# A change to a kernel

A Trainium2 kernel in raw Bass. Each change is traced through the code before it is run; then its result is given, and at the end why.

## The inputs

From the reference program:

~~~python
D_MODEL = 1024
BATCH = 1
SEQ = 256
DEPTH = 2
HEAD_DIM = 64
EPS = 1e-6
DA_HEADS = 4
DA_QK = HEAD_DIM
DA_V = 2 * HEAD_DIM
DA_WIDTH = DA_HEADS * DA_V
Q_BLOCK = 128
ROPE_THETA = 500000.0
ROT_DIM = HEAD_DIM // 4
SC_WIDTH = 256
SC_GROUPS = 4
CONV_W = 3
GLA_HEADS = 4
GLA_DK = 32
GLA_DV = 64
GLA_KW = GLA_HEADS * GLA_DK
GLA_VW = GLA_HEADS * GLA_DV
GLA_GATE_RANK = 16
GLA_GATE_TEMP = 16.0
GLA_CHUNK = 64
MIX_WIDTH = DA_WIDTH + SC_WIDTH + GLA_VW
IN_SIZES = (DA_HEADS * 2 * DA_QK, DA_HEADS * 2 * DA_QK, DA_WIDTH,
            SC_WIDTH, SC_WIDTH, SC_WIDTH,
            GLA_KW, GLA_KW, GLA_VW, GLA_VW, GLA_GATE_RANK)
IN_WIDTH = 3088
PEER_HEADS = 8
PEER_NKEYS = 128
PEER_EXPERTS = PEER_NKEYS * PEER_NKEYS
PEER_HALF = 128
PEER_QDIM = 2 * PEER_HALF
PEER_TOPK = 16
PEER_TOKEN_BLOCK = 128
GRID_W = 64
CTX_LEN = 256
N_MOD = 6
NORM_EPS = 1e-6
LN_EPS = 1e-5
A_WIDTH = 3 * D_MODEL // 4
A_HEAD_DIM = 64
A_HEADS = A_WIDTH // A_HEAD_DIM
A_RANK_W = 64
A_RANK_A = 64
def setup_inputs(seed=0):
    out = dict(first_inputs(seed))
    for name, value in second_inputs(seed + 1).items():
        if name != "x":
            out[name + "_2"] = value
    return out
def setup_inputs(seed=0):
    import zlib
    import numpy as np
    out = dict(_drawn_inputs(seed))
    spreads = {}
    factors = {'diff_norm': 2.687,
     'gla_norm': 3.771,
     'norm_ffn': 3.918,
     'l0_norm1_2': 4.778,
     'l0_w2_2': 7.631,
     'l0_a0_2': 4.387,
     'l0_lnx_g_2': 29.627,
     'l0_lnx_b_2': 29.146,
     'l0_norm2_2': 12.306,
     'l1_mod_b_2': 3.251,
     'l1_norm1_2': 8.0,
     'l1_q_norm_2': 8.0,
     'l1_k_norm_2': 8.0,
     'l1_dw_b_2': 64.0,
     'l1_cn_g_2': 64.0,
     'l1_cn_b_2': 64.0,
     'l1_norm2_2': 35.703,
     'norm_f_2': 7.949}
    for name, (base, spread) in spreads.items():
        noise = np.random.default_rng([zlib.crc32(name.encode()), seed]).standard_normal(out[name].shape)
        drawn = base * np.exp(spread * noise) if base else spread * noise
        out[name] = jnp.asarray(drawn.astype(out[name].dtype))
    for name, factor in factors.items():
        out[name] = (out[name] * factor).astype(out[name].dtype)
    return out
~~~

## The kernel

This version passes the check below. Parts that the changes do not touch are left out, as marked.

~~~python
from contextlib import ExitStack, contextmanager
from itertools import accumulate, chain
import numpy as np
import concourse.bass as bass
from concourse import mybir
F32 = mybir.dt.float32
U32 = mybir.dt.uint32
I32 = mybir.dt.int32
ALU = mybir.AluOpType
ACT = mybir.ActivationFunctionType
AX_X = mybir.AxisListType.X
P = 128
D = 1024
# ... lines 14 to 21 left out
PK_H, PK_KEYS, PK_TOP = 8, 128, 16
SLOTS = PK_H * PK_TOP
# ... lines 24 to 45 left out
    row, col = p[:, None] % CH, np.arange(CH)[None, :]
    upper, upper_eq = row < col, row <= col
    out["chunk_masks"] = np.concatenate([upper, upper_eq] * 2, axis=1)
    out["chunk_half"] = row // 16 == col // 16
    out["chunk_lower"] = (row > col) & (row // 16 == col // 16)
    out["chunk_eye"] = row == col
    out["chunk_of"] = p[:, None] // CH == np.arange(P // CH)[None, :]
    out["eye64"] = (p[:, None] % 64 == np.arange(64)[None, :])
    out["mean256"] = np.full((P, P), 1.0 / 256)
    pos = np.arange(SEQ)
    inv2 = f(10000.0) ** (-np.arange(0, 32, 2, dtype=f) / f(32))
    ang2 = np.stack([(pos // 64).astype(f)[:, None] * inv2, (pos % 64).astype(f)[:, None] * inv2], axis=1)
    for name, fn in (("axial_cos", np.cos), ("axial_sin", np.sin)):
        out[name] = fn(ang2.astype(np.float64)).reshape(2, P, 32).transpose(1, 0, 2).reshape(P, 64)
    out["reset"] = np.broadcast_to(np.arange(512) % CH != 0, (P, 512))
    n = np.arange(SEQ, dtype=np.float64)
    ang = 2 * np.pi * ((n[:, None] * n[None, :]) % SEQ) / SEQ
    out["dft_t_cos"] = (np.cos(ang) / 16).reshape(2, P, SEQ).transpose(1, 0, 2).reshape(P, -1)
    out["dft_t_sin"] = (np.sin(ang) / 16).reshape(2, P, SEQ).transpose(1, 0, 2).reshape(P, -1)
    c = p % 64
    angc = 2 * np.pi * ((c[:, None] * c[None, :]) % 64) / 64
    same = p[:, None] // 64 == p[None, :] // 64
    out["dft_c_cos"] = np.where(same, np.cos(angc) / 8, 0)
    out["dft_c_nsin"] = np.where(same, -np.sin(angc) / 8, 0)
    return {k: np.ascontiguousarray(v, dtype=f) for k, v in out.items()}
def layer_constants():
    rows = []
    for i in range(2):
        lam = 0.8 - 0.6 * np.exp(-0.3 * i)
        rows.append([lam, 1.0 - lam, i * EXPERTS])
    return np.ascontiguousarray(np.broadcast_to(np.array(rows, np.float32)[:, None, :], (2, P, 3)))
_n = [0]
@contextmanager
def stage(nc, *signals):
    _n[0] += 1
    with ExitStack() as s:
        sems = [s.enter_context(nc.semaphore(f"s{_n[0]}_{name}")) for name in signals]
        with nc.Block(f"stage{_n[0]}_{signals[0]}", no_gpsimd_drain=True) as block:
            yield (block, *sems)
        nums = sorted(x.num for x in sems)
        starts = [n for n in nums if n - 1 not in nums]
        for a in starts:
            nc.sync.sem_clear(range(a, min(n + 1 for n in nums if n >= a and n + 1 not in nums)))
        nc.all_engine_barrier(sem_only=True)
def linker(engine, sem):
    count = [0]
    def link(ins):
        count[0] += 1
        ins.then_inc(sem, 1)
        engine.wait_ge(sem, count[0])
    return link
def view(ap, *dims, off=0):
    return bass.AP(ap.tensor, ap.offset + off, [list(ap.ap[0])] + [list(d) for d in dims])
def bcast_row(row, n):
    return row.partition_broadcast(n)
class Core:
    def __init__(self, ps, tiles):
        self.ps = ps
        self.ident = tiles["ident"]
        self.ones64 = tiles["ones64"]
        self.headsel = tiles["headsel"]
        self.iota16 = tiles["iota16"]
        self.iota128 = tiles["iota128"]
        self.inv_freq = tiles["inv_freq"]
        self.chunk_masks = tiles["chunk_masks"]
        self.chunk_lower = tiles["chunk_lower"]
        self.chunk_half = tiles["chunk_half"]
        self.chunk_eye = tiles["chunk_eye"]
        self.chunk_of = tiles["chunk_of"]
        self.eye64 = tiles["eye64"]
        self.mean256 = tiles["mean256"]
        self.axial_cos = tiles["axial_cos"]
        self.axial_sin = tiles["axial_sin"]
        self.causal = self.reset = self.dft_t_cos = self.dft_t_sin = self.dft_c_cos = self.dft_c_nsin = None
MIXER_CONSTS = ("causal", "reset", "dft_t_cos", "dft_t_sin", "dft_c_cos", "dft_c_nsin")
def load_consts(nc, ctx, consts, names):
    tiles = {name: ctx.enter_context(nc.sbuf_tensor(f"c_{name}{_n[0]}", [P, consts[name].shape[1]], F32)) for name in names}
    with stage(nc, "consts_in") as (block, consts_in):
        @block.sync
        def _(sp):
            for name in names:
                sp.dma_start(tiles[name][:], consts[name]).then_inc(consts_in, 16)
            sp.wait_ge(consts_in, 16 * len(names))
# ... lines 129 to 136 stand in the diff
        G = s.enter_context(nc.sbuf_tensor(f"G{_n[0]}", [P, D], F32))
        MR = [[s.enter_context(nc.sbuf_tensor(f"MR{_n[0]}_{n}{m}", [P, D], F32)) for m in range(2)] for n in range(len(mods))]
        junk = s.enter_context(nc.sbuf_tensor(f"nj{_n[0]}", [P, D], F32))
        st = s.enter_context(nc.sbuf_tensor(f"st{_n[0]}", [P, 4, T], F32))
        with stage(nc, "gain_in", "early_in", "squares", "mean_sq", "root", "act_step", "dve_step", "normed", "turned", "turned_out") as (
                block, gain_in, early_in, squares, mean_sq, root, act_step, dve_step, normed, turned, turned_out):
            @block.sync
            def _(sp):
                sp.dma_start(G[:], bcast_row(gain, P)).then_inc(gain_in, 16)
                for n, rows in enumerate(mods):
                    for m in range(2):
                        sp.dma_start(MR[n][m][:], bcast_row(rows[m], P)).then_inc(gain_in, 16)
                for to, src in early:
                    sp.dma_start(to, src).then_inc(early_in, 16)
                if early:
                    sp.wait_ge(early_in, 16 * len(early))
            @block.scalar
            def _(act):
                link = linker(act, act_step)
                for t in range(T):
                    link(act.activation(junk[:], X[:, t, :], ACT.Square, accum_out=st[:, 0, t:t + 1]))
                act.sem_inc(squares, 1)
                act.wait_ge(mean_sq, 1)
                act.activation(st[:, 2, :], st[:, 1, :], ACT.Sqrt).then_inc(root, 1)
                if HT is not None:
                    for t in range(T):
                        for half in range(2):
                            act.wait_ge(turned, 2 * t + half + 1)
                            act.copy(HT[:, 4 * half:4 * half + 4, t * P:(t + 1) * P],
                                     c.ps[2 * t + half][:].rearrange("p (a b) -> p a b", a=4)).then_inc(turned_out, 1)
            @block.vector
            def _(dve):
                link = linker(dve, dve_step)
                dve.wait_ge(gain_in, 16 + 32 * len(mods))
                for n in range(len(mods)):
                    link(dve.scalar_tensor_tensor(MR[n][0][:], MR[n][0][:], 1.0, G[:], ALU.add, ALU.mult))
                dve.wait_ge(squares, 1)
                dve.tensor_scalar(st[:, 1, :], st[:, 0, :], 1.0 / D, EPS, ALU.mult, ALU.add).then_inc(mean_sq, 1)
                dve.wait_ge(root, 1)
                link(dve.reciprocal(st[:, 3, :], st[:, 2, :]))
                for t in range(T):
                    if mods:
                        link(dve.scalar_tensor_tensor(H[:, t, :], X[:, t, :], st[:, 3, t:t + 1],
                                                      MR[t // per][0][:], ALU.mult, ALU.mult))
                        dve.tensor_tensor(H[:, t, :], H[:, t, :], MR[t // per][1][:], ALU.add).then_inc(normed, 1)
                    else:
                        dve.scalar_tensor_tensor(H[:, t, :], X[:, t, :], st[:, 3, t:t + 1], G[:],
                                                 ALU.mult, ALU.mult).then_inc(normed, 1)
            @block.tensor
            def _(pe):
                if HT is None:
                    return
                for t in range(T):
                    pe.wait_ge(normed, t + 1)
                    for k in range(KT):
                        ins = pe.transpose(c.ps[2 * t + k // 4][:, (k % 4) * P:(k % 4 + 1) * P],
                                           H[:, t, k * P:(k + 1) * P], c.ident[:])
                        if k % 4 == 3:
                            ins.then_inc(turned, 1)
def load_all(sp, load, w_in, pairs, n_chunks, first):
    if first is not None:
        sp.sem_inc(w_in[0], 16)
    else:
        load(sp, 0, 0)
    if pairs:
        load(sp, 0, 1)
    if pairs > 1:
        with sp.Fori(1, pairs) as i:
            load(sp, i, 0)
            load(sp, i, 1)
    if pairs and n_chunks % 2:
        load(sp, pairs, 0)
def linear_stage(nc, c, W, n_chunks, width, lhs, T, put, rows=P, gate=None, first=None):
    kt = W.shape[1]
    pairs = n_chunks // 2
    nb = 2 if pairs else 1
    with ExitStack() as s:
        wb = [first if b == 0 and first is not None else s.enter_context(nc.sbuf_tensor(f"wb{_n[0]}_{b}", [P, kt, width], F32))
              for b in range(nb)]
        tmp = s.enter_context(nc.sbuf_tensor(f"gated{_n[0]}", [P, width], F32)) if gate else None
# ... lines 217 to 270 left out
def linear_t_stage(nc, c, W, n_chunks, blocks, HT, tokens, put, first=None):
# ... lines 272 to 274 left out
    with ExitStack() as s:
        wb = [first if b == 0 and first is not None else s.enter_context(nc.sbuf_tensor(f"wt{_n[0]}_{b}", [P, kt, width], F32))
# ... lines 277 to 352 left out
def in_order(*programs):
    heads = [[next(program, None), program] for program in programs]
    while any(tick is not None for tick, _ in heads):
        head = min((h for h in heads if h[0] is not None), key=lambda h: h[0])
# ... lines 357 to 359 left out
class Shares:
    def __init__(self, every):
# ... lines 362 to 365 left out
        self.vector_upto = [m + 1 - n for m, n in enumerate(self.tensor_upto)]
# ... lines 367 to 369 left out
class PeerRoom:
    def __init__(self, nc, scope, per_head, beside=None):
        def sb(name, n, dt=F32):
            return scope.enter_context(nc.sbuf_tensor(f"{name}{_n[0]}", [P, n], dt))
        self.nk = PK_H if per_head else 1
        self.slots = RING if beside is None else beside.ring
        ring = sb("ring", self.slots * D)
        self.ring = ring[:].rearrange("p (n d) -> p n d", d=D)
        self.operands = sb("operands", OPERANDS)[:] if beside is None else beside.region[:, 0:OPERANDS]
        self.lists = sb("lists", LISTS)[:]
        self.search_i = sb("search_i", 3 * PK_H * PK_TOP + 2 * SLOTS, U32)
        n = KT * PK_CHUNK * P
        if beside is None:
            self.pieces = [((2 * i, 2 * i + 2), ring[:, i * n:(i + 1) * n]) for i in range(4)]
            self.heads_before = {i: i // 2 + 2 for i in range(0, 16, 4)}
        else:
            self.pieces = [((0, 2), ring[:, 0:n]), ((2, 4), ring[:, n:2 * n]), ((4, 6), beside.region[:, OPERANDS:OPERANDS + n]),
                           ((6, 7), ring[:, 2 * n:2 * n + n // 2]), ((7, 8), beside.inputs[:, 0:n // 2])]
# ... lines 388 to 402 left out
def peer_early(nc, scope, w_q, keys, per_head, beside=None):
    room = PeerRoom(nc, scope, per_head, beside)
# ... lines 405 to 411 left out
def peer(nc, c, X, H, w_q, room, per_head, u, v, base, gate_row=None, beside=None):
    T = 2
    nk, ring, raw, HT, slots_n = room.nk, room.ring, room.raw, room.HT, room.slots
    shares = Shares(2 if beside is None else 3)
    with ExitStack() as s:
        def sb(name, shape, dt=F32):
            return s.enter_context(nc.sbuf_tensor(f"{name}{_n[0]}", shape, dt))
        QT = room.operand(2 * PK_H * T * P).rearrange("p (n t) -> p n t", n=2 * PK_H)
        KY = room.operand(2 * nk * P)
        sc = room.list_of(2 * PK_H * P)
        sc2 = room.list_of(2 * PK_H * P)
        top = room.list_of(2 * PK_H * PK_TOP).rearrange("p (n k) -> p n k", k=PK_TOP)
        top_f = room.list_of(2 * PK_H * PK_TOP).rearrange("p (n k) -> p n k", k=PK_TOP)
        best = room.list_of(PK_H * PK_TOP).rearrange("p (n k) -> p n k", k=PK_TOP)
        part_f = room.list_of(2 * SLOTS).rearrange("p (m n) -> p m n", m=2)
        row = room.list_of(SLOTS)
        top_i = room.search_i[:, 0:2 * PK_H * PK_TOP].rearrange("p (n k) -> p n k", k=PK_TOP)
        best_i = room.search_i[:, 2 * PK_H * PK_TOP:3 * PK_H * PK_TOP]
        part_i = room.search_i[:, 3 * PK_H * PK_TOP:].rearrange("p (m n) -> p m n", m=2)
        shift = sb("shift", [P, T, PK_H, PK_TOP])
        esum = sb("esum", [P, 2, PK_H])
# ... lines 433 to 442 left out
        names = [f"w_in{n}" for n in range(1, PIECES)] + [f"landed{k}" for k in range(slots_n)]
        others = () if beside is None else beside.SIGNALS
        with stage(nc, "keys_turned", "keys_out", "projected", "queries_out", "scored", "scores_out", "step", "shifted",
                   "exped", "decoded", "used", "tensor_used", "diag_ready", "gelu_done", "weighed", "sums_out",
                   *names, *others) as (
                block, keys_turned, keys_out, projected, queries_out, scored, scores_out, step, shifted,
                exped, decoded, used, tensor_used, diag_ready, gelu_done, weighed, sums_out, *sems):
            w_in, landed = (None, *sems[0:PIECES - 1]), sems[PIECES - 1:PIECES - 1 + slots_n]
            if beside is not None:
                beside.begin(sems[PIECES - 1 + slots_n:], projected, queries_out, scored, scores_out)
            ROWS = 2 * T * SLOTS
            LAST = shares.tensor_rows[-1] % SLOTS
            def tensor(pe):
# ... lines 456 to 460 left out
                def project(h):
# ... lines 462 to 465 left out
                    if h >= 4:
                        pe.wait_ge(queries_out, h - 3)
# ... lines 468 to 474 left out
                def score(p):
                    t, first, last = PARTS[p]
                    pe.wait_ge(queries_out, last)
# ... lines 478 to 495 left out
                for k, m in enumerate(shares.tensor_rows):
# ... lines 497 to 501 left out
                    pe.wait_ge(landed[m % slots_n], 16 * (m // slots_n + 1))
                    for half in range(2):
                        ins = pe.matmul(c.ps[SUM_BANKS[half]][:], diag[:, k % DIAGS, :],
                                        ring[:, m % slots_n, half * HALF_D:(half + 1) * HALF_D], start=(n == 1), stop=(n == LAST))
                    ins.then_inc(tensor_used, 1)
            def scalar(act):
                def queries(*heads):
                    for h in heads:
                        act.wait_ge(projected, h + 1)
                        act.copy(QT[:, 2 * h:2 * h + 2, :].rearrange("p a b -> p (a b)"), c.ps[h % 4][:]).then_inc(queries_out, 1)
                def scores(p):
# ... lines 513 to 516 left out
                    for i, bank in enumerate(PART_BANKS[p]):
                        ins = act.copy(sc[:, (2 * first + 4 * i) * P:(2 * first + 4 * i + 4) * P], c.ps[bank][:])
# ... lines 519 to 537 left out
                for t in range(T):
# ... lines 539 to 543 left out
                    act.wait_ge(used, shares.vector_upto[2 * t * SLOTS + SLOTS - 1])
                    act.activation(weight[:, t, :], dots[:, t, :], ACT.Gelu).then_inc(gelu_done, 1)
                    act.wait_ge(weighed, t + 1)
                    for k, m in enumerate(shares.tensor_rows):
# ... lines 548 to 550 left out
                        if n // shares.every >= DIAGS:
                            yield m - shares.every * DIAGS + 1
                        if k >= DIAGS:
                            act.wait_ge(tensor_used, k - DIAGS + 1)
                        act.activation(diag[:, k % DIAGS, :], c.ident[:], ACT.Copy, scale=weight[:, t, n:n + 1]).then_inc(diag_ready, 1)
            def vector(dve):
                steps = [0]
                def mark(ins):
                    ins.then_inc(step, 1)
                    steps[0] += 1
                    return steps[0]
                def top16(rows, width, out_v, out_i):
                    def at(buf, i):
                        return buf[:, i * width:(i + 1) * width]
                    for i in rows:
                        n = mark(dve.max(out_v[:, i, 0:8], at(sc, i)))
                        yield
                    dve.wait_ge(step, n)
                    for i in rows:
                        dve.max_index(out_i[:, i, 0:8], out_v[:, i, 0:8], at(sc, i))
                        yield
                    for i in rows:
                        n = mark(dve.match_replace(at(sc2, i), out_v[:, i, 0:8], at(sc, i), -3.0e38))
                        yield
                    dve.wait_ge(step, n)
                    for i in rows:
                        n = mark(dve.max(out_v[:, i, 8:16], at(sc2, i)))
                        yield
                    dve.wait_ge(step, n)
                    for i in rows:
                        n = mark(dve.max_index(out_i[:, i, 8:16], out_v[:, i, 8:16], at(sc2, i)))
                        yield
                    dve.wait_ge(step, n)
                def search(p):
                    t, first, last = PARTS[p]
                    nh = last - first
                    hs, rows = slice(first, last), slice(2 * first, 2 * last)
                    slots, off = slice(first * PK_TOP, last * PK_TOP), first * 2 * PK_TOP
                    cells = slice(first * 256, last * 256)
                    ns = nh * PK_TOP
                    dve.wait_ge(scores_out, p + 1)
                    yield from top16(range(2 * first, 2 * last), PK_KEYS, top, top_i)
                    dve.tensor_copy(top_f[:, rows], top_i[:, rows])
                    n = mark(dve.tensor_tensor(sc[:, cells].rearrange("p (h i j) -> p h i j", h=nh, i=PK_TOP),
                                               view(top, [32, nh], [1, PK_TOP], [0, PK_TOP], off=off),
                                               view(top, [32, nh], [0, PK_TOP], [1, PK_TOP], off=off + 16), ALU.add))
                    yield
                    dve.wait_ge(step, n)
                    yield from top16(range(first, last), PK_TOP * PK_TOP, best, best_i.rearrange("p (n k) -> p n k", k=PK_TOP))
                    dve.tensor_tensor(shift[:, t, hs], best[:, hs], view(best[:, hs], [PK_TOP, nh], [0, PK_TOP]),
                                      ALU.subtract).then_inc(shifted, 1)
                    yield
                    dve.tensor_scalar(part_i[:, 0, slots], best_i[:, slots], 4, None, ALU.logical_shift_right)
                    n = mark(dve.tensor_scalar(part_i[:, 1, slots], best_i[:, slots], 15, None, ALU.bitwise_and))
                    yield
                    dve.wait_ge(step, n)
                    n = mark(dve.tensor_copy(part_f[:, :, slots], part_i[:, :, slots]))
                    yield
                    for m in range(2):
                        dve.wait_ge(step, n)
                        n = mark(dve.tensor_tensor(sc[:, cells].rearrange("p (a b) -> p a b", b=16),
                                                   view(part_f[:, m, slots], [1, ns], [0, 16]),
                                                   view(c.iota16[:], [0, ns], [1, 16]), ALU.is_equal))
                        yield
                        dve.wait_ge(step, n)
                        n = mark(dve.tensor_tensor(sc2[:, cells].rearrange("p (h k a) -> p h k a", h=nh, a=16),
                                                   sc[:, cells].rearrange("p (h k a) -> p h k a", h=nh, a=16),
                                                   view(top_f, [32, nh], [0, PK_TOP], [1, 16], off=off + 16 * m), ALU.mult))
                        yield
                        dve.wait_ge(step, n)
                        n = mark(dve.tensor_reduce(e12[:, m, slots], sc2[:, cells].rearrange("p (a b) -> p a b", b=16),
                                                   AX_X, ALU.add))
                        yield
                    dve.wait_ge(step, n)
                    n = mark(dve.scalar_tensor_tensor(row[:, slots], e12[:, 0, slots], float(PK_KEYS), e12[:, 1, slots],
                                                      ALU.mult, ALU.add))
                    yield
                    dve.wait_ge(step, n)
                    if base is not None:
                        n = mark(dve.tensor_scalar(row[:, slots], row[:, slots], base, None, ALU.add))
                        yield
                        dve.wait_ge(step, n)
# ... lines 633 to 642 stand in the diff
                    sh = shift[:, t].rearrange("p a b -> p (a b)")
                    dve.wait_ge(exped, (3, 5)[t])
                    n = mark(dve.tensor_reduce(esum[:, 0, :], shift[:, t], AX_X, ALU.add))
                    yield
                    dve.wait_ge(step, n)
                    n = mark(dve.reciprocal(esum[:, 1, :], esum[:, 0, :]))
                    yield
                    dve.wait_ge(step, n)
                    n = mark(dve.tensor_tensor(gate[:].rearrange("p (a b) -> p a b", b=PK_TOP), shift[:, t],
                                               view(esum[:, 1, :], [1, PK_H], [0, PK_TOP]), ALU.mult))
                    yield
                    dve.wait_ge(step, n)
                    dve.wait_ge(gelu_done, t + 1)
                    dve.tensor_tensor(weight[:, t, :], weight[:, t, :], gate[:], ALU.mult).then_inc(weighed, 1)
                    yield
                def weighted(m):
                    t, _, n = row_of(m)
                    i = shares.vector_upto[m] - shares.vector_upto[(2 * t + 1) * SLOTS] + 1 - int(shares.on_tensor((2 * t + 1) * SLOTS))
                    to = acc[:, i % 2, :]
                    dve.wait_ge(landed[m % slots_n], 16 * (m // slots_n + 1))
                    if i <= 2:
                        dve.tensor_scalar(to, ring[:, m % slots_n, :], weight[:, t, n:n + 1], None,
                                          ALU.mult).then_inc(used, 1)
                    else:
                        dve.wait_ge(used, shares.vector_upto[m] - 2)
                        dve.scalar_tensor_tensor(to, ring[:, m % slots_n, :], weight[:, t, n:n + 1], to,
                                                 ALU.mult, ALU.add).then_inc(used, 1)
                def finish(t):
                    dve.wait_ge(used, shares.vector_upto[(2 * t + 2) * SLOTS - 1])
                    n = mark(dve.tensor_tensor(acc[:, 0, :], acc[:, 0, :], acc[:, 1, :], ALU.add))
                    yield
                    dve.wait_ge(step, n)
                    dve.wait_ge(tensor_used, shares.tensor_upto[(2 * t + 2) * SLOTS - 1])
                    for half in range(2):
                        cols = slice(half * HALF_D, (half + 1) * HALF_D)
                        ins = dve.tensor_tensor(acc[:, 0, cols], acc[:, 0, cols], c.ps[SUM_BANKS[half]][:], ALU.add)
                        if half == 0:
                            yield
                    ins.then_inc(sums_out, 1)
                    yield
                    dve.wait_ge(sums_out, t + 1)
                    if gate_row is not None:
                        n = mark(dve.tensor_tensor(acc[:, 0, :], acc[:, 0, :], gate_row, ALU.mult))
                        yield
                        dve.wait_ge(step, n)
                    n = mark(dve.tensor_tensor(X[:, t, :], X[:, t, :], acc[:, 0, :], ALU.add))
                    yield
                    dve.wait_ge(step, n)
                yield -1
                for b in range(KEY_BANKS):
                    dve.wait_ge(keys_turned, b + 1)
                    width = min(512, 2 * nk * P)
                    dve.tensor_copy(KY[:, b * 512:b * 512 + width], c.ps[4 + b][:, 0:width]).then_inc(keys_out, 1)
                for _ in search(0):
                    pass
                later = (chain(search(1), search(2)), iter(()))
                next_tile = (chain(search(3), search(4)), iter(()))
                finishing = iter(())
                for t in range(T):
                    weights = weigh(t)
                    for n in range(SLOTS):
                        yield 2 * t * SLOTS + n
                        dot(t, n)
                        take(later[t], 3)
                        if n >= 8:
                            take(finishing, 1)
                        if 100 <= n < 103:
                            take(weights, 1)
                    yield (2 * t + 1) * SLOTS
                    take(next_tile[t], 6)
                    for _ in weights:
                        pass
                    dve.wait_ge(weighed, t + 1)
                    for n in range(SLOTS):
                        m = (2 * t + 1) * SLOTS + n
                        if not shares.on_tensor(m):
                            if n:
                                yield m
                            weighted(m)
                            take(next_tile[t], 3)
# ... lines 723 to 729 left out
            def _(sp):
# ... lines 731 to 733 left out
                if beside is not None:
                    beside.sync(sp)
            @block.gpsimd
            def _(pool):
                for m in range(ROWS):
# ... lines 739 to 742 left out
                    if m < slots_n:
                        if m in room.heads_before:
                            pool.wait_ge(projected, room.heads_before[m])
                    elif shares.on_tensor(m - slots_n):
                        pool.wait_ge(tensor_used, shares.tensor_upto[m - slots_n])
                    else:
                        pool.wait_ge(used, shares.vector_upto[m - slots_n])
                    place = t * SLOTS + n
                    pool.indirect_dma_start(
                        out=ring[:, m % slots_n, :], out_offset=None, in_=(u, v)[table],
                        in_offset=bass.IndirectOffsetOnAxis(ap=idx_u[:, place:place + 1], axis=0),
                    ).then_inc(landed[m % slots_n], 16)
                pool.wait_ge(used, shares.vector_upto[ROWS - 1])
                pool.wait_ge(tensor_used, shares.tensor_upto[ROWS - 1])
                pool.dma_reset()
            @block.tensor
            def _(pe):
                in_order(tensor(pe), *(() if beside is None else (beside.tensor(pe), beside.tensor_chain(pe))))
            @block.scalar
            def _(act):
                in_order(scalar(act), *(() if beside is None else (beside.scalar(act),)))
            @block.vector
            def _(dve):
                in_order(vector(dve), *(() if beside is None else (beside.vector(dve), beside.vector_chain(dve))))
# ... lines 767 to 801 left out
def head_norm_stage(nc, buf, sq, st, n, width, gain, eps=EPS, out_scale=None):
    b3 = buf.rearrange("p (n w) -> p n w", n=n)
    s3 = sq.rearrange("p (n w) -> p n w", n=n)
    with stage(nc, "dve_step", "mean_sq", "root") as (block, dve_step, mean_sq, root):
        @block.vector
        def _(dve):
# ... lines 808 to 813 left out
            if out_scale is not None:
# ... lines 815 to 821 left out
def first_mixer(nc, c, I, L, X, scratch, consts, ROPE):
    T = 2
    def row(name):
        return I[name][L]
    with ExitStack() as mx:
        def sm(name, shape, dt=F32):
            return mx.enter_context(nc.sbuf_tensor(f"{name}_{L}", shape, dt))
        H = sm("fb_H", [P, T, D])
        LC = sm("LC", [P, 3])
        c.causal = load_consts(nc, mx, consts, ["causal"])["causal"]
        HT = sm("fb_HT", [P, KT, T * P])
# ... lines 833 to 836 left out
        with ExitStack() as s:
# ... lines 838 to 841 left out
            norm_stage(nc, c, X, T, row("norm_mix"), H, HT, early=early)
            linear_stage(nc, c, W, 8, IN1 // 8, lambda k, t: HT[:, k, t * P:(t + 1) * P], T,
                         lambda dve, col, t, psum: dve.tensor_copy(PR[:, t, bass.ds(col, IN1 // 8)], psum), first=first)
        differential_attention(nc, c, I, L, LC, ROPE, PR, H, MT)
# ... lines 846 to 848 left out
        gla(nc, c, I, L, PR, H, MT, scratch, (Wo_first[:], Wo[:, :, 0:512]))
# ... lines 850 to 852 left out
def first_peer(nc, c, I, L, X, beside=None):
    with ExitStack() as s:
        H = s.enter_context(nc.sbuf_tensor(f"Hp{_n[0]}", [P, 2, D], F32))
# ... lines 856 to 858 left out
        room, early = peer_early(nc, s, w_q, keys, False, beside)
        early.append((LC[:], I["layer_consts"][L]))
        norm_stage(nc, c, X, 2, I["norm_ffn"][L], H, room.HT, early=early)
        peer(nc, c, X, H, w_q, room, False, I["peer_u"].rearrange("l e d -> (l e) d"),
             I["peer_v"].rearrange("l e d -> (l e) d"), LC[:, 2:3], None, beside)
def differential_attention(nc, c, I, L, LC, ROPE, PR, O, MT):
    with ExitStack() as s:
        def sb(name, shape, dt=F32):
# ... lines 867 to 994 left out
        def sb(name, shape, dt=F32):
# ... lines 996 to 1133 left out
def product_keys(nc, c, I, w, X, seq, mod_row, layer, beside=None):
    Xq = X[:, 2 * seq:2 * seq + 2, :]
    with ExitStack() as s:
        H = s.enter_context(nc.sbuf_tensor(f"Hf{_n[0]}", [P, 2, D], F32))
        G2 = s.enter_context(nc.sbuf_tensor(f"G2{_n[0]}", [P, D], F32))
        room, early = peer_early(nc, s, w("pq"), [w("sk1"), w("sk2")], True, beside)
        early.append((G2[:], bcast_row(mod_row(seq, 5), P)))
        norm_stage(nc, c, Xq, 2, w("norm2"), H, room.HT, [(mod_row(seq, 4), mod_row(seq, 3))], early=early)
        peer(nc, c, Xq, H, w("pq"), room, True, w("pu"), w("pv"), None, G2[:], beside)
def last_mixer(nc, c, w, X, mod_row):
    with ExitStack() as mx:
        HT = mx.enter_context(nc.sbuf_tensor("last_HT", [P, KT, 4 * P], F32))
# ... lines 1146 to 1151 left out
        with ExitStack() as hs:
            H = hs.enter_context(nc.sbuf_tensor("last_H", [P, 4, D], F32))
            norm_stage(nc, c, X, 4, w("norm1"), H, HT, [(mod_row(q, 1), mod_row(q, 0)) for q in range(2)],
# ... lines 1155 to 1228 left out
def rwkv_prelude(nc, c, w, consts, X, seq, kept, mod_row):
    S_ = SEQ
    NB = A_BLK
    with ExitStack() as s:
        def sb(name, shape, dt=F32):
# ... lines 1234 to 1238 left out
        HT = sb("HT", [P, KT, S_])
        Z = sb("Z", [P, 21, S_])
        with ExitStack() as s2:
            first = s2.enter_context(nc.sbuf_tensor(f"pre{seq}_first", [P, KT, 3 * P], F32))
            with ExitStack() as s3:
                H = s3.enter_context(nc.sbuf_tensor(f"pre{seq}_H", [P, 2, D], F32))
                norm_stage(nc, c, X[:, 2 * seq:2 * seq + 2, :], 2, w("norm1"), H, HT, [(mod_row(seq, 1), mod_row(seq, 0))],
# ... lines 1246 to 1319 left out
class Recurrence:
# ... lines 1321 to 1324 left out
    Q_BANKS = (3, 0, 1, 2)
    def __init__(self, nc, scope, c, w, kept, seq, ring, units=range(len(UNITS))):
        self.c, self.w, self.kept, self.seq, self.ring = c, w, kept, seq, ring
# ... lines 1328 to 1337 left out
        before = self.at
# ... lines 1339 to 1358 left out
    def begin(self, sems, projected, queries_out, scored, scores_out):
# ... lines 1360 to 1364 left out
        self.peer_projected, self.peer_queries_out, self.peer_scored, self.peer_scores_out = projected, queries_out, scored, scores_out
# ... lines 1366 to 1375 left out
    def sync(self, sp):
        sp.wait_ge(self.peer_projected, PK_H)
# ... lines 1378 to 1386 left out
    def tensor(self, pe):
# ... lines 1388 to 1392 left out
        for u, (_, d, pair) in enumerate(self.units):
# ... lines 1394 to 1396 left out
            if u == 0:
                pe.wait_ge(self.peer_queries_out, PK_H)
# ... lines 1399 to 1438 left out
            def level(n, g):
# ... lines 1440 to 1445 left out
                for j, t, qp, q in self.chunks(g):
                    def times(bank, to, left, right):
                        return pe.matmul(c.ps[bank][qp, to:to + CH], CM[qp, j, left, :], CM[qp, j, right, :],
# ... lines 1449 to 1465 left out
            def times_all(bank, g, left, right, signal):
                for j, t, qp, q in self.chunks(g):
                    ins = pe.matmul(c.ps[bank][qp, t * P:(t + 1) * P], left(qp, j), right[qp, j, :], start=True, stop=True,
# ... lines 1469 to 1491 left out
            for q in range(4):
                qp = slice(CH * q, CH * (q + 1))
                bank = c.ps[self.Q_BANKS[q]]
                for t in range(4):
# ... lines 1496 to 1502 left out
                    for g in range(2):
                        pe.matmul(bank[side(g), m_to], UA[qp, 4 * g + t, side(1 - g)], tok[qp, t, 1, side(g)],
                                  start=True, stop=True, tile_position=(CH * q, 64 * g))
                    for g in range(2):
                        pe.matmul(bank[side(g), g_to], tok[qp, t, 1, side(g)], UA[qp, 4 * g + t, side(g)],
                                  start=True, stop=False, tile_position=(CH * q, 64 * g))
                    for g in range(2):
                        ins = pe.matmul(bank[side(g), g_to], tok[qp, t, 2, side(g)], tok[qp, t, 3, side(g)],
# ... lines 1511 to 1614 left out
    def vector(self, dve):
# ... lines 1616 to 1629 left out
        for u, (_, d, pair) in enumerate(self.units):
# ... lines 1631 to 1724 left out
            for q in range(4):
                yield at(72 + 2 * q)
                dve.wait_ge(self.q_done, 4 * u + q + 1)
                bank = c.ps[self.Q_BANKS[q]]
                dve.tensor_tensor(self.MTs[:, q:NC:4, :], self.MTs[:, q:NC:4, :], four(bank[:, 0:256]), ALU.add)
                dve.tensor_copy(self.Gs[:, q:NC:4, :], four(bank[:, 256:512])).then_inc(self.q_out, 1)
# ... lines 1731 to 1861 left out
        def sb(name, shape, dt=F32):
# ... lines 1863 to 2055 left out
def program(nc, I, consts, out, v_scratch, mod_dram):
# ... lines 2057 to 2062 left out
    with ExitStack() as ctx:
        ctx.enter_context(nc.allow_non_contiguous_dma(reason="columns of small vectors"))
        c = setup(nc, ctx, consts)
        X = ctx.enter_context(nc.sbuf_tensor("X", [P, 4, D], F32))
        with stage(nc, "x_in") as (block, x_in):
            @block.sync
            def _(sp):
                sp.dma_start(X[:, 2:4, :], I["x"].rearrange("b (t p) d -> p (b t) d", p=P)).then_inc(x_in, 16)
                sp.dma_start(X[:, 0:2, :], I["ctx"].rearrange("b (t p) d -> p (b t) d", p=P)).then_inc(x_in, 16)
# ... lines 2072 to 2106 left out
    arrays, I, consts = {}, {}, {}
# ... lines 2108 to 2110 left out
        return nc.dram_tensor(name, a.shape, mybir.dt.from_np(a.dtype), kind="ExternalInput").ap()
# ... lines 2112 to 2122 left out
~~~

## The check

Each version is built for the chip and then run in the instruction-level simulator with its race detector on. The run must end, and the outputs must be finite and agree with the reference within bounds. A version can fail by a data race, a semaphore race, a deadlock, NaN or inf, wrong values, a read of memory that it has not written, or a refusal by the build. The simulator fills memory that was never written with NaN and refuses most reads of bytes that still belong to an earlier tile.

## Change 1, to the kernel above

~~~diff
--- before.py
+++ after.py
@@ -129,8 +129,10 @@
     return tiles
 def setup(nc, ctx, consts):
     tiles = load_consts(nc, ctx, consts, [name for name in consts if name not in MIXER_CONSTS])
-    banks = [ctx.enter_context(nc.psum_tensor(f"bank{i}", [P, 512], F32)) for i in range(8)]
-    return Core(banks, tiles)
+    banks = ctx.enter_context(nc.psum_tensor("banks", [P, 8, 512], F32))
+    core = Core([banks[:, i, :] for i in range(8)], tiles)
+    core.two = [banks[:, 2 * i:2 * i + 2, :].rearrange("p a b -> p (a b)") for i in range(4)]
+    return core
 def norm_stage(nc, c, X, T, gain, H, HT, mods=(), early=()):
     per = T // max(len(mods), 1)
     with ExitStack() as s:
@@ -633,10 +635,11 @@
                     places = slice(t * SLOTS + first * PK_TOP, t * SLOTS + last * PK_TOP)
                     dve.tensor_copy(idx_u[:, places], row[:, slots]).then_inc(decoded, 1)
                     yield
+                spare = c.two[0] if beside is None else None
                 def dot(t, n):
                     m = 2 * t * SLOTS + n
                     dve.wait_ge(landed[m % slots_n], 16 * (m // slots_n + 1))
-                    dve.tensor_tensor_reduce(out=ring[:, m % slots_n, :], in0=ring[:, m % slots_n, :], in1=H[:, t, :],
+                    dve.tensor_tensor_reduce(out=ring[:, m % slots_n, :] if spare is None else spare, in0=ring[:, m % slots_n, :], in1=H[:, t, :],
                                              scale=1.0, scalar=0.0, op0=ALU.mult, op1=ALU.add,
                                              accum_out=dots[:, t, n:n + 1]).then_inc(used, 1)
                 def weigh(t):
~~~

### Trace

1. Hunk one replaces eight [128, 512] PSUM tensors by one [128, 8, 512] tensor. `c.ps[i]` becomes an access pattern over bank i, and `c.two[i]` covers banks 2i and 2i+1 as 1024 fp32 columns. Hunk two sets `spare = c.two[0]` where `beside is None`. Hunk three sends the elementwise output of `dot` to `spare` (banks 0 and 1) instead of ring slot `m % slots_n`. `accum_out` remains `dots[:, t, n:n+1]` and the increment remains `used`.

2. Does the single tensor fit? 8 × 512 × 4 = 16384 bytes per partition, which is all of PSUM, the same as eight banks of 2048 bytes. `banks[:, i, :]` starts at byte 2048·i, so a matmul of up to 512 columns stays in one bank. Printed uses such as `c.ps[h % 4][:]`, `bank[:, 0:256]` and `c.ps[bank][qp, to:to + CH]` slice a two-dimensional pattern. The numbering closes.

3. Is the new operand legal? The output is fp32, [128, 1024], unit step, equal in shape to `in0` and `H[:, t, :]`. Both inputs are in SBUF. The Trainium skill's PSUM page lets VectorE write 4-byte dtypes to PSUM. The one-bank limit there concerns matmuls; that page does not say whether a VectorE write may span two banks, though the skill allows a read across several. No printed refusal follows.

4. Does anyone read the product that used to stay in the ring? `weigh` takes `weight`, which comes from `dots`; `weighted` reads a slot only after a later `landed` count, when the v row has arrived. The slot is freed through `used`, still incremented by the dot. Nothing printed consumes the product, so the values in `dots` are unchanged.

5. Who else has banks 0 and 1 in this stage? ACT drains projections with `act.copy(QT[:, 2 * h:2 * h + 2, :]..., c.ps[h % 4][:]).then_inc(queries_out, 1)`. Heads 0, 4 use bank 0, heads 1, 5 bank 1, heads 2, 6 bank 2, heads 3, 7 bank 3. PE guards reuse only by `queries_out` ≥ h−3: head 4 needs 1 and head 5 needs 2. Nothing there knows of a VectorE write.

6. Can dot(0, 0) run before heads 4 and 5 are done? Before it, VectorE passes `search(0)`, with `scores_out` ≥ 1, and `landed[0]` ≥ 16. The gather for m = 0 waits on `projected` ≥ `heads_before[0]` = 2; m = 4, 8 and 12 wait for 4, 6 and 8. `score(p)` waits `queries_out` ≥ `last`, the end of its own part. Thus m = 0 is held explicitly only to two projected heads. The graduated counts would be redundant if all eight heads always preceded part 0. The order of `project` and `score` calls and `PARTS` are left out, so this overlap is strongly suggested but not proven: VectorE would write banks 0 and 1 while PE fills them with heads 4 and 5 or ACT drains them.

7. Do the scores or sums meet the spare? `PART_BANKS` and `SUM_BANKS` are left out. `finish(0)` is interleaved into tile 1 dots from n = 8 and reads `SUM_BANKS`. The recurrence uses banks 3, 0, 1, 2 beside the peer, which points to sums in the upper banks. No claim is made beyond that.

8. What about two successive dots? Before, dot(0, 0) wrote slot 0 and dot(0, 1) wrote slot 1. Now both write banks 0 and 1 in full. The second waits for `landed[1]` ≥ 16, which its gather raises without waiting for the first dot while m < `slots_n`. No wait on `used` ≥ 1 stands between them. A middle trip m = s, s = `slots_n`, waits for a gather that needed the dot at m − s, not the one at m − 1. At n = 127 it is the same. The Trainium skill's VectorE page warns that the DRAIN is not a visibility fence between unsynchronised instructions; it measures read-after-write, not this write-after-write. In `norm_stage`, the ACT writes to one `junk` tile are each linked by a semaphore, whereas these have no such link.

9. Are any counts disturbed? `used`, `landed`, `decoded` and `dots` increments are unchanged, and no wait was removed. No cycle arises.

10. The riskiest access is the write to `spare`: it overwrites itself without a completion wait, and nothing printed orders it after the last use of banks 0 and 1 by projections 4 and 5. The likely first report is a data race or bank conflict in PSUM at the first dots without a companion. A pass remains possible if the hidden order finishes all heads before part 0 and in-order VectorE overwrites are accepted.

Verdict before the run: it fails with a data race (chance of passing: 24 in 100).

### Result

The version failed with a data race.

~~~text
PsumBankConflict: PSUM bank conflict (core 0): DVE WRITE(banks) and the earlier PE WRITE(banks) both use PSUM bank 0, partitions 0-31, and nothing orders them: the earlier instruction is PE instruction #521 and engine DVE is only synchronized with PE instructions through #489.
Prior Instruction I-3955 :  PE Matmult out=[dt.float32@banks_set+256:[[4096, 128], [1, 256]]] in=[dt.float32@operands19_set+1792:[[10240, 128], [1, 256]], dt.float32@ring19_set+11904:[[16384, 128], [1, 128]]] start_tensor_calc=False stop_tensor_calc=True tile_size=(128, 128) tile_position=(0, 0)  update:S[s21_projected]++1
Current Instruction I-4931 : DVE TENSOR_TENSOR_REDUCE wait:S[s21_landed0]>=16 out=[dt.float32@banks_set:[[4096, 128], [1, 1024]], dt.float32@dots20_set:[[256, 128], [1, 1]]] in=[dt.float32@ring19_set:[[16384, 128], [1, 1024]], dt.float32@Hp19_set:[[2048, 128], [1, 1024]], 0, 1] isa_opcode=174 verify=True op_name=TENSOR_TENSOR_REDUCE rd1_en=True subdim=0 shape=CustomDveShape.TTSS imm2=0.0 row=1 perf_max=0 stateful=False 
~~~

## Trying a fix

Steps 5 and 6 found it: PE #521 reads ring column 11904, so it is head 4's second half in bank 0, unordered before dot(0, 0). A repair must supply all eight `queries_out` counts before the dots, and for step 8's shared output, order after the preceding dot, here by a wait on its `used`.

~~~diff
--- before.py
+++ after.py
@@ -640,4 +640,6 @@
                     m = 2 * t * SLOTS + n
                     dve.wait_ge(landed[m % slots_n], 16 * (m // slots_n + 1))
+                    if spare is not None and n:
+                        dve.wait_ge(used, shares.vector_upto[m] - 1)
                     dve.tensor_tensor_reduce(out=ring[:, m % slots_n, :] if spare is None else spare, in0=ring[:, m % slots_n, :], in1=H[:, t, :],
                                              scale=1.0, scalar=0.0, op0=ALU.mult, op1=ALU.add,
@@ -699,4 +701,6 @@
                 for _ in search(0):
                     pass
+                if spare is not None:
+                    dve.wait_ge(queries_out, PK_H)
                 later = (chain(search(1), search(2)), iter(()))
                 next_tile = (chain(search(3), search(4)), iter(()))
~~~

ACT raises `queries_out` to 8 only after `projected` reached 8 and its copies finished, so banks 0 and 1 are clear of projections. The `used` wait counts exactly the earlier VectorE rows; at n = 0 of tile 1, the weights' waits already order it. The remaining risks are left-out `PART_BANKS` or `SUM_BANKS` naming banks 0 or 1, and an ACT order that needs a dot before the last query copy. The recurrence's use of banks 0 to 3 makes the first less likely. Chance of passing: 69 in 100.

The patched version passed the check.

The run confirms that the two waits together clear the check; neither hunk was tested alone, so the need for the `used` wait is unproven, and the patched version was not run on a chip. The reported dot is the one at n = 0, which the `used` wait skips, so only the wait on `queries_out` can have ordered the reported pair. It cures the fault. The output stays in PSUM, but more order is added than the banks need: heads 4 and 5 are the last projections there, so `queries_out` ≥ 6 would cover them if ACT copies the heads in order; its calls are left out. The statement before the run that a repair must supply all eight counts is therefore too strong. Overlap of the first dots with the copies of heads 6 and 7 is given up.

## Why change 1 failed

The rule comes from the message and the Trainium skill's PSUM page: two engines may not use one bank and quadrant unordered. In the unchanged kernel the dot wrote its own ring slot. The gather's wait on `projected` and the dot's wait on `landed` protected that slot, but do not reach the projections of heads 4 and 5, the last in banks 0 and 1.

A chip could be harmed. The PSUM page measured PE-write against VectorE-write collisions as an error with lost writes, and an undrained query could be overwritten. Actual overlap on a chip: not run.

The trace in hindsight. The verdict before the run was right. Steps 5 and 6 decided it, and they hold: head 4 reuses bank 0, and the first gather waits for only two projected heads. Step 1 miscounts the diff, which has two hunks, the second holding both `spare` and the changed `dot`.

Step 6 left the order of `project` and `score` open; the message settles it for the build, since nothing ordered head 4 before the first dot. Step 3's doubt closes for the build and simulator only. Step 7's placement of the sums was a guess; the pass reports no conflict there but does not print the banks.

Step 8's concern, consecutive dots rewriting one spare unlinked, is not the reported pair, and no run tested it alone. The patched version links them all the same: `used` ≥ `vector_upto[m] - 1` covers the dot at m − 1; for m = 16 that is 16.

To carry over. When an output moves to PSUM banks that other engines also use, check that each of its writes is ordered against every access of another engine to the same bank and quadrant, earlier or later, both writer and drain. A wait for the write's own input does not by itself give that order.
